# A change to a kernel

A Trainium2 kernel in raw Bass. Each change is traced through the code before it is run; then its result is given, and at the end why.

## The inputs

From the reference program:

~~~python
D_MODEL = 1024
BATCH = 1
SEQ = 512
DEPTH = 1
MEM_LEN = 256
MIX_WIDTH = D_MODEL
GDN_HEADS = 4
GDN_HEAD_DIM = 128
GDN_WIDTH = GDN_HEADS * GDN_HEAD_DIM
CFM_WIDTH = MIX_WIDTH - GDN_WIDTH
GDN_SHORT_CONV = 4
CHUNK = 64
CFM_KERNEL = 31
XATTN_HEADS = 4
XATTN_HEAD_DIM = D_MODEL // XATTN_HEADS
D_FF = 2816
FFN_CONV = 3
EPS = 1e-6
IN_COLS = 4 * GDN_WIDTH + 2 * GDN_HEADS + 2 * CFM_WIDTH
DEPTH_2 = 2
N_A_LAYERS = DEPTH_2 // 2
N_B_LAYERS = DEPTH_2 - N_A_LAYERS
RET_HEADS = 4
RET_QK_DIM = 256
RET_V_DIM = 512
RET_WIDTH = RET_HEADS * RET_V_DIM
RET_QK_WIDTH = RET_HEADS * RET_QK_DIM
RET_CHUNK = 128
ROPE_BASE = 10000.0
SB_HEADS = 8
SB_QK_DIM = 128
SB_V_DIM = 256
SB_QK_WIDTH = SB_HEADS * SB_QK_DIM
SB_WIDTH = SB_HEADS * SB_V_DIM
SB_BLOCK = 128
_drawn_inputs = setup_inputs
def setup_inputs(seed=0):
    out = dict(first_inputs(seed))
    for name, value in second_inputs(seed + 1).items():
        if name != "x":
            out[name + "_2"] = value
    return out
def setup_inputs(seed=0):
    import zlib
    import numpy as np
    out = dict(_drawn_inputs(seed))
    spreads = {}
    factors = {'cfm_ln_b': 3.114,
     'ffn_conv_b': 2.749,
     'ret_norm_post_2': 5.823,
     'kv_norm_2': 6.609,
     'sb_norm_pre_2': 6.175,
     'sb_norm_post_2': 6.991}
    for name, (base, spread) in spreads.items():
        noise = np.random.default_rng([zlib.crc32(name.encode()), seed]).standard_normal(out[name].shape)
        drawn = base * np.exp(spread * noise) if base else spread * noise
        out[name] = __import__('jax').numpy.asarray(drawn.astype(out[name].dtype))
    for name, factor in factors.items():
        out[name] = (out[name] * factor).astype(out[name].dtype)
    return out
~~~

## The kernel

This version passes the check below. Parts that the changes do not touch are left out, as marked.

~~~python
from contextlib import ExitStack
import numpy as np
import concourse.bass as bass
from concourse import mybir
F32 = mybir.dt.float32
F32R = mybir.dt.float32r
ALU = mybir.AluOpType
ACT = mybir.ActivationFunctionType
AXX = mybir.AxisListType.X
T = 512
NB = 4
EPS = 1e-6
# ... lines 13 to 38 left out
    def wait_ge(self, sem, value):
        if self.had.get(sem.name, 0) < value:
            self.had[sem.name] = value
            self.e.wait_ge(sem, value)
# ... lines 43 to 45 left out
    def wait_ge(self, *a, **k):
        return self
    def then_inc(self, *a, **k):
        return self
# ... lines 50 to 58 left out
class Side:
# ... lines 60 to 70 left out
    def ticks(self, n):
        for _ in range(n):
# ... lines 73 to 76 left out
def bc(ap, n):
    return ap.unsqueeze(2).broadcast_to([ap.shape[0], ap.shape[1], n])
def bm(ap, n):
    return ap.unsqueeze(1).broadcast_to([ap.shape[0], n, ap.shape[1]])
# ... lines 81 to 110 left out
def program(nc, A, out):
    root = ExitStack()
    with root:
        def sem(n):
# ... lines 115 to 120 stand in the diff
        SL = [alloc(root, f"sl{i}", [128, SLAB], F32R) for i in range(NSPL)]
        XH = alloc(root, "xh", [128, 8, T], F32R)
        XL = alloc(root, "xl", [128, 8, T], F32R)
        X2HU = alloc(root, "x2hu", [128, 4, T], F32R)
# ... lines 125 to 127 left out
        ONE = alloc(root, "one", [128, 128])
        RB = alloc(root, "rb", [128, T])
        RC = alloc(root, "rc", [128, 16])
        MSQ = alloc(root, "msq", [128, 16])
# ... lines 132 to 140 stand in the diff
        KQ = KM[:].rearrange("p (a b) m -> p a (b m)", b=2)
        VM = QK0[:].rearrange("p a t -> p (a t)").rearrange("p (b c) -> p b c", b=2)
        with ExitStack() as ph:
            XW = [alloc(ph, f"u_x{i}", [128, 1024]) for i in range(4)]
# ... lines 145 to 168 left out
        with ExitStack() as ph:
# ... lines 170 to 172 left out
            SX = alloc(ph, "sx", [128, 16])
        with ExitStack() as ph:
            UP = [alloc(ph, f"up{i}", [128, T + 4]) for i in range(4)]
            UC = [alloc(ph, f"uc{i}", [128, T]) for i in range(4)]
        with ExitStack() as ph:
# ... lines 178 to 192 stand in the diff
        MXH = X2HU[:].rearrange("p k (a t) -> p (k a) t", a=2)
        MXL = X2LU[:].rearrange("p k (a t) -> p (k a) t", a=2)
        ABT = VF[0:8, :]
# ... lines 196 to 204 stand in the diff
        ab = SMV[:, 0:32].rearrange("p (b c) -> p b c", c=8)
        def sv(i, n=16):
            return SMV[:, 32 + i * 16:32 + i * 16 + n]
        def sv3(i):
# ... lines 209 to 211 left out
        def xt(k):
            return (QK0, ACC)[k // 4][:, k % 4, :]
# ... lines 214 to 223 left out
        RR = (slice(0, 64), slice(64, 128))
# ... lines 225 to 241 left out
        d_prm, d_cst, d_wab, d_mem, d_cm, d_ch, d_cs, d_dd, d_sb = (
# ... lines 243 to 246 left out
        hi, lo, used = sig("w_hi"), sig("w_lo"), sig("slab_done")
# ... lines 248 to 265 left out
        rtv, rta, rtm, rtg = sig("ret_vec"), sig("ret_act"), sig("ret_ps"), sig("ret_pool")
        stv, sta, stm = sig("stick_vec"), sig("stick_act"), sig("stick_ps")
        signals = [d_prm, d_cst, d_wab, d_mem, d_cm, d_ch, d_cs, d_dd, d_sb, *d_x, *d_h, *d_w, hi, lo, used, xh, xl,
                   x2h, x2l, sq, sa, cs, ms, pw, dg, rw, rb, zero, hvp, yr, cv, cva, wabh, wabl, lgt, lgp, dcv, dca, vtp, vts,
                   gmm, gdv, gac, ggp, memh, meml, memq, glv, gla, tpd, tpa, tpp, kmv, vma, gtv, gta, lnv, lna, lnp,
                   lnq, onv, onp, onq, ya, yv, hv, axm, axv, axa, ffv, ffa, rtv, rta, rtm, rtg, stv, sta, stm]
        order = weight_order()
        at = {key: j for j, key in enumerate(order)}
# ... lines 274 to 280 left out
        TH = (slice(0, 256), slice(256, 512))
# ... lines 282 to 297 left out
        RVB = ((6, 5, 0, 1), (0, 1, 2, 3), (0, 1, 2, 3), (0, 1, 2, 3))
# ... lines 299 to 303 left out
        def hsq(k):
            return ACC[:, k // 2, TH[k % 2]]
        def tensor_program(e):
            pe = Lane(e)
            bg, fg, side = Side(), Side(), Side()
            rel = [[] for _ in range(8)]
# ... lines 310 to 315 left out
            def three(dst, wh, wl, ah, al, start, stop):
                e.matmul(dst, wh, ah, start=start, stop=False, skip_group_check=True)
                e.matmul(dst, wl, ah, start=False, stop=False, skip_group_check=True)
                return e.matmul(dst, wh, al, start=False, stop=stop, skip_group_check=True)
            def one(dst, a, b, start, stop):
                return e.matmul(dst, a, b, start=start, stop=stop, skip_group_check=True)
            def beat():
                bg.tick()
                fg.tick()
                side.tick()
# ... lines 326 to 395 left out
            def bcast(key, b, n=T):
                pe.wait_ge(*dg[key])
                one(bank(b)[:, 0:n], ONE[:], DG[:, 0:n], True, True).then_inc(*rw(key))
# ... lines 399 to 596 left out
            def mem():
# ... lines 598 to 609 left out
                one(bank(3)[:, 0:256], ONE[:], DG[:, 0:256], True, True).then_inc(*rw("mem"))
# ... lines 611 to 636 left out
            def cfm_norm():
# ... lines 638 to 648 left out
                one(b[:], ONE[:], DG[:], True, True).then_inc(*lnp("mrow"))
# ... lines 650 to 662 left out
                one(b[:], ONE[:], DG[:], True, True).then_inc(*lnp("vrow"))
                rel[5] = [(lnv, ("sc", 3))]
                yield
            def gdn_out(p):
# ... lines 667 to 675 left out
                for h in range(2):
# ... lines 677 to 679 left out
                    one(b[:], ONE[:], DG[:], True, True).then_inc(*onp((p, "row", h)))
# ... lines 681 to 725 left out
            def boundary(b, j0, moving, beats):
                for hf in range(2):
                    c = TH[hf]
                    for k in range(8):
# ... lines 730 to 748 left out
                        for tb in range(2):
                            t = one(PS[4][:, 2 * hf + tb:2 * hf + tb + 1], hsq(k)[:, tb * 128:tb * 128 + 128], ONE[:, 0:1],
# ... lines 751 to 760 left out
            def attend(h):
                Q, Pm = QX[h % 2], PM[h % 2]
                for u in range(2):
# ... lines 764 to 766 left out
                    for v in range(2):
                        c = slice((2 * u + v) * 128, (2 * u + v) * 128 + 128)
# ... lines 769 to 774 left out
                for _ in range(3):
# ... lines 776 to 785 left out
                for et in range(2):
                    B = 4 + et
                    b = bank(B)
                    for mb in range(2):
                        pe.wait_ge(*axa[("pt", h, mb)])
                        pe.wait_ge(*vma[(h // 2, mb)])
                        c = slice(h * 256 + et * 128, h * 256 + et * 128 + 128)
# ... lines 793 to 816 left out
            for part, (a0, b0) in enumerate(FFN):
# ... lines 818 to 837 left out
            def retain(h):
                for s in range(NB):
# ... lines 840 to 842 left out
                    pe.wait_ge(*rtv[("rot", h, 1, 1)])
                    for d_ in range(2):
                        t = one(b[:, 0:n], KR[:, d_, s * 128:s * 128 + 128], QR[:, d_, s * 128:T], d_ == 0, d_ == 1)
                    t.then_inc(*rtm(("s", h, s)))
                    rel[B] = [(rtv, ("sc", h, s))]
                    yield
# ... lines 849 to 859 stand in the diff
                while not gated[h]:
                    yield
                yield
                for et in range(4):
                    B = 4 + et % 2
                    b = bank(B)
                    pe.wait_ge(*rtv[("g", h, 3)])
                    for tb in range(NB):
                        t = e.transpose(b[:, tb * 128:tb * 128 + 128], GR[:, tb, et * 128:et * 128 + 128], IDN[:])
# ... lines 869 to 873 left out
            for h in range(4):
                if h == 0:
                    boundary(3, j, [(X, "b3")] * 3, 2)
                for i in range(4):
                    if h:
                        slab(j + i, X, "b3", at_bank=[i])
                    rel[i] = [(rtv, ("tm", h, i))]
# ... lines 881 to 887 stand in the diff
                    rel[tb] = [(rta, ("g", h, tb))]
                gated[h] = True
                j += 12
                if h % 2:
# ... lines 892 to 901 left out
            def weights(p, h):
                ZZ = ZZS[h]
                for s in range(NB):
# ... lines 905 to 907 left out
                    pe.wait_ge(*stv[("q", p, 1)])
                    t = one(b[:, 0:n], KS[:, h, s * 128:s * 128 + 128], QS[:, h, s * 128:T], True, True)
                    t.then_inc(*stm(("z", p, h, s)))
                    rel[B] = [(stv, ("z", p, h, s))] + ([(sta, ("z", p, h, s))] if n > 128 else [])
# ... lines 912 to 914 left out
                for _ in range(4):
                    yield
                for s in range(NB):
# ... lines 918 to 928 stand in the diff
                        yield
            def values(p, h):
                ZZ = ZZS[h]
                for et in range(2):
# ... lines 933 to 936 left out
                    for s in range(NB):
                        n = (4 - s) * 128
                        pe.wait_ge(*sta[("w", p, h, s)])
                        pe.wait_ge(*(sta if p == 3 and s % 2 else stv)[("v", p, s)])
                        t = one(b[:, T - n:T], VS[:, s, h * 256 + et * 128:h * 256 + et * 128 + 128],
                                ZZ[:, SOFF[s]:SOFF[s] + n], s == 0, s == 3)
                    t.then_inc(*stm(("o", p, h, et)))
                    rel[B] = [(stv, ("o", p, h, et))]
# ... lines 945 to 958 left out
            for p in range(4):
                if p == 0:
                    boundary(4, j, [(X, "b4"), (X, "b4"), (X2, "2b4")], 2)
                for i in range(4):
# ... lines 963 to 966 left out
                    rel[i] = [(stv, ("k" if i < 2 else "q", p, i % 2))]
# ... lines 968 to 977 left out
                for part in ("gv" if p == 3 else "vg"):
                    if part == "v":
                        tokens(j, X, "b4", SVB[p])
                        for tb in range(NB):
                            rel[SVB[p][tb]] = [(sta, ("v", p, tb)) if p == 3 and tb % 2 else (stv, ("v", p, tb))]
                        flow["v"].add(p)
                    else:
                        for kk in range(4):
                            slab(j + kk, X2, "2b4", at_bank=[kk])
                            rel[kk] = [(stv, ("g", p, kk))]
# ... lines 988 to 993 left out
        def scalar_program(e):
# ... lines 995 to 997 left out
            def beat(n=1):
                for _ in range(n):
                    bg.tick()
                    fg.tick()
                    side.tick()
                    gp.tick()
            def ahead(n):
                while st["hi"] < min(n, NS):
# ... lines 1006 to 1009 left out
                    e.activation(SH[j % NSPL][:], RAW[j % NRAW][:], ACT.Copy).then_inc(*hi(j))
# ... lines 1011 to 1027 left out
            def y_rstd(b, hf):
# ... lines 1029 to 1032 left out
                e.activation(YR[:, TH[hf]], PS[7][:, TH[hf]], ACT.Ln, scale=1.0 / 1024, bias=EPB[:]).then_inc(
                    *yr((b, hf, "ln")))
                ac.wait_ge(*yr[(b, hf, "ln")])
                e.activation(YR[:, TH[hf]], YR[:, TH[hf]], ACT.Exp, scale=-0.5).then_inc(*yr((b, hf)))
# ... lines 1037 to 1041 left out
            def tile_hi(b, k, hf, g, dst, s, key, free):
                ac.wait_ge(*hv[(b, k, hf)])
                ac.wait_ge(*free)
                e.activation(dst[:, k, TH[hf]], H[:, k, TH[hf]], ACT.Copy, scale=prm(g[0], g[1] + k)).then_inc(
# ... lines 1046 to 1049 left out
            for k in range(8):
                ac.wait_ge(*d_x[k // 2][k // 2])
                e.activation(XH[:, k, :], xt(k), ACT.Copy, scale=prm("norm_g", k)).then_inc(*xh(("x", k)))
# ... lines 1053 to 1057 left out
                if k == 5:
                    ac.wait_ge(*d_wab["wab"])
                    e.activation(WABH[:], WAB, ACT.Copy).then_inc(*wabh(0))
# ... lines 1061 to 1068 left out
            def decay():
                ac.wait_ge(*dcv["cum"])
                e.activation(sv(5), sv(3), ACT.Exp).then_inc(*dca("eg"))
                ac.wait_ge(*dcv["rest"])
                e.activation(sv(7), sv(7), ACT.Exp).then_inc(*dca("ekd"))
                yield
                yield
                for p in range(2):
                    for h in range(2):
                        ac.wait_ge(*dcv[("diff", p, h)])
                        e.activation(hd(R4[p], h), PS[6 + h][:], ACT.Exp).then_inc(*dca(("ea", p, h)))
# ... lines 1080 to 1084 left out
            def relu_exp(p):
                ac.wait_ge(*dcv[("diff", p, 1)])
                e.activation(UA[p], UA[p], ACT.Relu, scale=-1.0).then_inc(*dca(("relu", p)))
                ac.wait_ge(*dca[("relu", p)])
                e.activation(UA[p], UA[p], ACT.Exp, scale=-1.0).then_inc(*dca(("dec", p)))
            def chain(p):
# ... lines 1091 to 1100 left out
                e.activation(UT[p], PS[KBANK[p][0]][:], ACT.Copy).then_inc(*gac((p, "tl", 0)))
                yield
                for n_ in range(5):
                    yield
                    if n_ < 4:
                        ac.wait_ge(*gmm[(p, "tx", n_)])
                        e.activation(UT[p], PS[KBANK[p][0]][:], ACT.Copy).then_inc(*gac((p, "tl", n_ + 1)))
                    yield
                yield
                for h in range(2):
                    ac.wait_ge(*gmm[(p, "u", h)])
                    e.activation(hd(R3[p], h), PS[KBANK[p][h]][:], ACT.Copy).then_inc(*gac((p, "u", h)))
                yield
                for par in range(2):
                    ac.wait_ge(*gmm[(p, "w", par)])
                    dst = R1[p].rearrange("p (g q c) -> p g q c", q=2, c=64)[:, :, par, :]
                    e.activation(dst, g3(PS[KBANK[p][par]][:]), ACT.Copy).then_inc(*gac((p, "w", par)))
# ... lines 1118 to 1120 left out
                for h in range(2):
                    ac.wait_ge(*gmm[(p, "o", 7)])
                    e.activation(QK[:, h, :], PS[6 + h][:], ACT.Copy).then_inc(*gac((p, "ot", h)))
            def mem():
                for k in range(8):
                    ac.wait_ge(*d_mem["mem"])
                    e.activation(MXH[:, k, :], mt(k), ACT.Copy, scale=prm("mem_g", k)).then_inc(*memh(("m", k)))
# ... lines 1128 to 1134 left out
            def taps_gp(c):
                for j in range(31):
# ... lines 1137 to 1139 left out
                    if j == 0:
                        e.activation(ACC[:, c, :], src, ACT.Identity, scale=w, bias=prm("cb", c)).then_inc(*tpa((c, 0)))
                    else:
# ... lines 1143 to 1149 left out
                        e.activation(tmps[j % 2], src, ACT.Copy, scale=w).then_inc(*tpa((c, j)))
# ... lines 1151 to 1159 left out
            e.activation(LNC[:, 12:16], PRM[:, PCOL["alog"]:PCOL["alog"] + 4], ACT.Exp).then_inc(*dca("ea"))
            e.activation(sv3(0), ab[:, :, 0:4], ACT.Abs).then_inc(*dca("abs"))
            ac.wait_ge(*dca["abs"])
            e.activation(sv(0), sv(0), ACT.Exp, scale=-1.0).then_inc(*dca("exp"))
            ac.wait_ge(*dca["exp"])
            e.activation(sv(0), sv(0), ACT.Ln, bias=1.0).then_inc(*dca("ln"))
# ... lines 1166 to 1198 left out
            def cfm_norm():
                yield
                yield
                for c in range(4):
                    ac.wait_ge(*lnv[("xc", c)])
                    ac.wait_ge(*(lnp[("var", c - 2)] if c >= 2 else onp[(0, "cs")]))
                    e.activation(SQ[c % 2][:], ACC[:, c, :], ACT.Square).then_inc(*lnq(c))
                yield
                yield
            def cfm_tail(c):
                ac.wait_ge(*lnv[("sc", c)])
                e.activation(ACC[:, c, :], ACC[:, c, :], ACT.Silu, bias=prm("lb", c)).then_inc(*lna(c))
                ac.wait_ge(*lna[c])
                ac.wait_ge(*used[39])
                e.activation(X2H[:, 4 + c, :], ACC[:, c, :], ACT.Copy).then_inc(*x2h(("2mix", 4 + c)))
# ... lines 1214 to 1220 left out
            def head_hi(k):
                ac.wait_ge(*onv[(k // 2, "fin", k % 2)])
                e.activation(X2H[:, k, :], GT[:, k, :], ACT.Copy).then_inc(*x2h(("2mix", k)))
            def mem_v(cg, j):
                for tb in range(2):
# ... lines 1226 to 1228 left out
                    e.activation(VM[:, tb, cg * 512:cg * 512 + 512], PS[2 * cg + tb][:],
                                 ACT.Copy, scale=LNC[:, 2 + tb:3 + tb]).then_inc(*vma((cg, tb)))
# ... lines 1231 to 1262 left out
            def y_first(y, b, m, j, bk, src_used=None):
# ... lines 1264 to 1266 left out
                e.activation(Y[:, m, :], PS[bk][:], ACT.Copy).then_inc(*ya((y, m)))
            def y_half(b, m, hf, j, mt=1):
                if b < 3:
# ... lines 1270 to 1272 left out
                    e.activation(Y[:, m, TH[hf]], src, ACT.Copy).then_inc(*ya((f"y{b}", m, hf)))
# ... lines 1274 to 1276 left out
            def boundary(b, j, j0, pres, beats, mt=1):
# ... lines 1278 to 1300 left out
                if j0:
# ... lines 1302 to 1304 left out
                    for _ in range(16):
# ... lines 1306 to 1313 left out
            def attend(h):
                Pm = PM[h % 2]
                for u in range(2):
# ... lines 1317 to 1319 left out
                    for v in range(2):
                        tb = 2 * u + v
                        e.activation(Pm[:, tb, :], PS[4 + u][:, v * 256:v * 256 + 256], ACT.Exp, scale=1.0 / 16,
                                     bias=SX[:, 4 + tb:5 + tb],
                                     accum_out=SX[:, 8 + tb:9 + tb]).then_inc(*axa(("e", h, tb)))
                    yield
                for _ in range(3):
                    yield
                for mb in range(2):
# ... lines 1329 to 1331 left out
                    e.activation(PT[:, mb, :], PS[4 + mb][:], ACT.Copy).then_inc(*axa(("pt", h, mb)))
                yield
                for et in range(2):
                    ac.wait_ge(*axm[("o", h, et)])
                    ac.wait_ge(*used[47])
                    e.activation(X2H[:, 2 * h + et, :], PS[4 + et][:], ACT.Copy).then_inc(*x2h(("2o", 2 * h + et)))
# ... lines 1338 to 1358 left out
            for part, (a0, b0) in enumerate(FFN):
                n = 2 * (b0 - a0)
                src = f"2f{part}"
                def up_act(i, part=part, src=src, j=j):
# ... lines 1363 to 1365 left out
                    else:
                        ac.wait_ge(*ffv[("m", part, i)])
                        ac.wait_ge(*used[j - 1])
                        e.activation(X2H[:, i // 2, :], UC[(i - 1) % 4][:], ACT.Copy).then_inc(*x2h((src, i // 2)))
# ... lines 1370 to 1388 left out
                for m in range(8 if part < 2 else 4):
                    if m >= 3:
                        beat(2)
                        ahead(min(j + m + 5, j + 8) if part == 2 else j + m + 5)
                    if part == 0:
                        y_first("y3", 0, m, j + m, m if m < 3 else m % 4)
                    elif part == 2:
# ... lines 1396 to 1402 stand in the diff
                while not gated[h]:
                    yield
                yield
                for et in range(4):
# ... lines 1407 to 1412 left out
                    e.activation(X2H[:, kk, :], PS[4 + et % 2][:], ACT.Copy).then_inc(*x2h((f"2r{h // 2}", kk)))
# ... lines 1414 to 1417 left out
            for h in range(4):
# ... lines 1419 to 1423 left out
                        beat(2)
                        ahead(j + i + 5)
                bg.drain()
# ... lines 1427 to 1438 stand in the diff
                    beat(2)
                    ahead(j + 8 + g + 5)
                for tb in range(NB):
# ... lines 1442 to 1444 left out
                    e.activation(GR[:, tb, :], PS[tb][:], ACT.Silu, scale=RC[:, tb:tb + 1]).then_inc(*rta(("g", h, tb)))
# ... lines 1446 to 1466 left out
            def weights(p, h):
                ZZ = ZZS[h]
                for s in range(NB):
                    n, o = (4 - s) * 128, SOFF[s]
                    if n > 128:
                        ac.wait_ge(*stm[("z", p, h, s)])
                        ac.wait_ge(*stv[("z", p, h, s)])
                        if p:
                            ac.wait_ge(*stm[("o", p - 1, h, 1)])
                        e.activation(ZZ[:, o + 128:o + n], PS[4 + s % 2][:, 128:n], ACT.Copy).then_inc(
                            *sta(("z", p, h, s)))
                    if s % 2:
                        yield
                flow["z"] += 1
                e.preload_act_table_set("natural_log_exp_and_others")
                ac.wait_ge(*stv[("z", p, h, 3)])
# ... lines 1483 to 1494 stand in the diff
                    ac.wait_ge(*stv[("c", p, h, s)])
                    e.activation(ZZ[:, o:o + n], ZZ[:, o:o + n], ACT.Exp).then_inc(*sta(("w", p, h, s)))
                    if s % 2:
                        yield
            def values(p, h):
                for et in range(2):
# ... lines 1501 to 1503 left out
                    ac.wait_ge(*stv[("o", p, h, et)])
                    if p:
                        ac.wait_ge(*used[at[("sout", 4 * p - 1)]])
                    e.activation(MH[:, kk, :], GS[:, kk, :], ACT.Copy).then_inc(*x2h((f"2s{p}", kk)))
                    yield
            def sout(p):
# ... lines 1510 to 1515 left out
                for n in range(4 if p < 3 else 2):
# ... lines 1517 to 1519 left out
                    for m in range(2):
                        mm = 2 * n + m
                        if p == 0:
                            y_first("y5", 0, mm, j + n, 2 * (n % 2) + m)
                        elif p == 3:
# ... lines 1525 to 1530 stand in the diff
                for i in range(4):
                    if p:
                        beat(2)
# ... lines 1534 to 1546 left out
                for part in ("gv" if p == 3 else "vg"):
                    for i in range(4):
                        beat(2)
                        ahead(j + i + (4 if p == 3 and part == "v" and i == 3 else 5))
                        if part == "g":
                            ac.wait_ge(*stv[("g", p, i)])
                            e.activation(GS[:, i, :], GS[:, i, :], ACT.Silu).then_inc(*sta(("g", p, i)))
                            flow["g"].add((p, i))
                    if part == "v":
                        if p == 3:
                            for tb in (1, 3):
                                ac.wait_ge(*used[j + 3 if tb == 3 else (j + 3, tb)])
                                ac.wait_ge(*stm[("o", p - 1, 1, 1)])
                                e.activation(VS[:, tb, :], PS[SVB[p][tb]][:], ACT.Copy,
                                             scale=RC[:, tb:tb + 1]).then_inc(*sta(("v", p, tb)))
# ... lines 1562 to 1568 left out
        def vector_program(e):
# ... lines 1570 to 1572 left out
            def beat(n=1, taps=1):
                for _ in range(n):
                    bg.tick()
                    fg.tick()
                    side.tick()
                    tp.ticks(taps)
            def low(n):
                while st["lo"] < min(n, NS):
                    j = st["lo"]
                    ve.wait_ge(*hi[j])
                    e.tensor_tensor(SL[j % NSPL][:], RAW[j % NRAW][:], SH[j % NSPL][:].bitcast(F32),
                                    ALU.subtract).then_inc(*lo(j))
# ... lines 1585 to 1590 left out
            def rstd_diag(key):
                ve.wait_ge(*pw[key])
                diag(DG[:], NB, RC[:, 0:NB]).then_inc(*dg(key))
# ... lines 1594 to 1599 left out
            for k in range(8):
                ve.wait_ge(*xh[("x", k)])
                e.scalar_tensor_tensor(XL[:, k, :], xt(k), prm("norm_g", k), XH[:, k, :].bitcast(F32), ALU.mult,
                                       ALU.subtract).then_inc(*xl(("x", k)))
                if k == 2:
                    low(4)
                if k == 5:
                    ve.wait_ge(*wabh[0])
                    e.tensor_tensor(WABL[:], WAB, WABH[:].bitcast(F32), ALU.subtract).then_inc(*wabl(0))
# ... lines 1609 to 1626 left out
            def decay():
# ... lines 1628 to 1630 left out
                e.tensor_tensor(sv(7), sv(4), sv(3), ALU.subtract).then_inc(*dcv("rest"))
# ... lines 1632 to 1648 left out
            def chain(p):
# ... lines 1650 to 1716 left out
                for n in range(8):
# ... lines 1718 to 1720 left out
                    e.tensor_tensor(VN[R, :, tb, :], U4[R, :, tb, :],
                                    A_[R, 0:256].rearrange("p (h c) -> p h c", h=2), ALU.subtract).then_inc(
# ... lines 1723 to 1733 left out
            def mem():
                for k in range(8):
                    ve.wait_ge(*memh[("m", k)])
                    e.scalar_tensor_tensor(MXL[:, k, :], mt(k), prm("mem_g", k), MXH[:, k, :].bitcast(F32), ALU.mult,
                                           ALU.subtract).then_inc(*meml(("m", k)))
# ... lines 1739 to 1749 left out
            def taps(c):
                for q in range(31):
                    w = prm("cw", c * 31 + q)
                    src = CP[:, c, 2 + q:2 + q + T]
                    if q == 0:
# ... lines 1755 to 1757 left out
                        e.tensor_scalar(ACC[:, c, :], src, w, prm("cb", c), ALU.mult, ALU.add).then_inc(*tpd((c, q)))
                    else:
                        ve.wait_ge(*tpd[(c, q - 1)])
                        e.scalar_tensor_tensor(ACC[:, c, :], src, w, ACC[:, c, :], ALU.mult, ALU.add).then_inc(
# ... lines 1762 to 1900 left out
            for c in range(4):
                ve.wait_ge(*lnp["vrow"])
                e.scalar_tensor_tensor(ACC[:, c, :], ACC[:, c, :], prm("lg", c), PS[5][:], ALU.mult,
                                       ALU.mult).then_inc(*lnv(("sc", c)))
            for k in WOUT_K:
                if k >= 4:
                    ve.wait_ge(*x2h[("2mix", k)])
                    e.tensor_tensor(X2L[:, k, :], ACC[:, k - 4, :], X2H[:, k, :].bitcast(F32), ALU.subtract).then_inc(
# ... lines 1909 to 1929 left out
            def boundary(b, j, j0, gpost, pres, beats):
# ... lines 1931 to 1935 left out
                def second(k, hf):
                    c = TH[hf]
                    ve.wait_ge(*hv[(b, k, hf)])
                    for g, hi_, lo_, s, s2, key in pres:
                        ve.wait_ge(*s[(key, k, hf)])
                        e.scalar_tensor_tensor(lo_[:, k, c], H[:, k, c], prm(g[0], g[1] + k), hi_[:, k, c].bitcast(F32),
                                               ALU.mult, ALU.subtract).then_inc(*s2((key, k, hf)))
# ... lines 1943 to 1978 left out
            def attend(h):
# ... lines 1980 to 1996 left out
                for et in range(2):
                    kk = 2 * h + et
                    ve.wait_ge(*x2h[("2o", kk)])
                    e.tensor_tensor(X2L[:, kk, :], PS[4 + et][:], X2H[:, kk, :].bitcast(F32), ALU.subtract).then_inc(
# ... lines 2001 to 2032 left out
            def late_lo():
                for part, i in late:
                    ve.wait_ge(*x2h[(f"2f{part}", i // 2)])
                    e.tensor_tensor(X2L[:, i // 2, :], UC[(i - 1) % 4][:], X2H[:, i // 2, :].bitcast(F32),
                                    ALU.subtract).then_inc(*x2l((f"2f{part}", i // 2)))
# ... lines 2038 to 2069 left out
            for part, (a0, b0) in enumerate(FFN):
# ... lines 2071 to 2103 left out
            def rot(h, q):
# ... lines 2105 to 2109 left out
                ve.wait_ge(*rtv[("tm", h, 2 * q + 1)])
                e.tensor_tensor(dst[:, 0, :], TM[0][:], cos, ALU.mult)
                e.tensor_tensor(TM[2][:], TM[1][:], sin, ALU.mult).then_inc(*rtv(("s0", h, q)))
                ve.wait_ge(*rtv[("s0", h, q)])
                e.tensor_tensor(dst[:, 0, :], dst[:, 0, :], TM[2][:], ALU.subtract).then_inc(*rtv(("rot", h, q, 0)))
                e.tensor_tensor(dst[:, 1, :], TM[0][:], sin, ALU.mult)
                ve.wait_ge(*rtv[("rot", h, q, 0)])
                e.tensor_tensor(TM[2][:], TM[1][:], cos, ALU.mult).then_inc(*rtv(("s1", h, q)))
                ve.wait_ge(*rtv[("s1", h, q)])
                e.tensor_tensor(dst[:, 1, :], dst[:, 1, :], TM[2][:], ALU.add).then_inc(*rtv(("rot", h, q, 1)))
            def rqk(h, i, j):
# ... lines 2121 to 2129 stand in the diff
                    ve.wait_ge(*rtm[("s", h, s)])
# ... lines 2131 to 2139 stand in the diff
                    e.bn_stats(BN[:, tb, 0:6], b[:]).then_inc(*rtv(("b1", h, tb)))
                    ve.wait_ge(*rtv[("b1", h, tb)])
                    e.bn_aggr(BN[:, tb, 6:8], BN[:, tb, 0:6]).then_inc(*rtv(("b2", h, tb)))
                    ve.wait_ge(*rtv[("b2", h, tb)])
# ... lines 2144 to 2149 stand in the diff
                                    ALU.mult).then_inc(*rtv(("n", h, tb)))
                while not gated[h]:
                    yield
                for tb in range(NB):
                    ve.wait_ge(*rta[("g", h, tb)])
                    ve.wait_ge(*rtv[("n", h, tb)])
                    e.tensor_tensor(GR[:, tb, :], GR[:, tb, :], SQB[tb][:], ALU.mult).then_inc(*rtv(("g", h, tb)))
                yield
                for et in range(4):
# ... lines 2159 to 2161 left out
                    e.tensor_tensor(X2L[:, kk, :], PS[4 + et % 2][:], X2H[:, kk, :].bitcast(F32),
                                    ALU.subtract).then_inc(*x2l((src, kk)))
# ... lines 2164 to 2166 left out
            for h in range(4):
# ... lines 2168 to 2172 left out
                        beat(2)
                    rqk(h, i, j)
                    low(j + i + 4)
                bg.drain()
# ... lines 2177 to 2189 stand in the diff
                    low(j + 8 + g + 4)
                    beat(2)
                gated[h] = True
                j += 12
# ... lines 2194 to 2208 left out
            def weights(p, h):
                ZZ = ZZS[h]
                for s in range(NB):
                    o = SOFF[s]
                    ve.wait_ge(*stm[("z", p, h, s)])
                    ve.wait_ge(*d_sb["low"])
                    if p:
                        ve.wait_ge(*stm[("o", p - 1, h, 1)])
                    e.tensor_tensor(ZZ[:, o:o + 128], PS[4 + s % 2][:, 0:128], BIG[:], ALU.min).then_inc(
                        *stv(("z", p, h, s)))
                    if s % 2:
                        yield
                flow["z"] += 1
# ... lines 2222 to 2233 stand in the diff
                        yield
            def values(p, h):
                for et in range(2):
                    kk = 2 * h + et
# ... lines 2238 to 2240 left out
                    ve.wait_ge(*sta[("g", p, kk)])
                    e.tensor_tensor(GS[:, kk, :], GS[:, kk, :], PS[6 + et][:], ALU.mult).then_inc(
                        *stv(("o", p, h, et)))
                    ve.wait_ge(*stv[("o", p, h, et)])
                    ve.wait_ge(*x2h[(f"2s{p}", kk)])
                    e.tensor_tensor(ML[:, kk, :], GS[:, kk, :], MH[:, kk, :].bitcast(F32), ALU.subtract).then_inc(
# ... lines 2247 to 2265 left out
            for p in range(4):
# ... lines 2267 to 2270 left out
                for i in range(4):
# ... lines 2272 to 2278 left out
                    if i < 2:
                        e.tensor_tensor(KS[:, i, :], PS[i][:], RB[:], ALU.mult).then_inc(*stv(("k", p, i)))
                    else:
                        e.scalar_tensor_tensor(QS[:, i - 2, :], PS[i][:], 128.0 ** -0.5, RB[:], ALU.mult,
                                               ALU.mult).then_inc(*stv(("q", p, i - 2)))
# ... lines 2284 to 2294 left out
                for part in ("gv" if p == 3 else "vg"):
                    if part == "v":
# ... lines 2297 to 2299 left out
                        for tb in range(NB):
                            if p < 3 or tb % 2 == 0:
# ... lines 2302 to 2304 left out
                                e.tensor_scalar(VS[:, tb, :], PS[SVB[p][tb]][:], RC[:, tb:tb + 1], None,
                                                ALU.mult).then_inc(*stv(("v", p, tb)))
# ... lines 2307 to 2310 left out
                    else:
                        for kk in range(4):
# ... lines 2313 to 2316 left out
                            e.tensor_tensor(GS[:, kk, :], PS[kk][:], RB[:], ALU.mult).then_inc(*stv(("g", p, kk)))
# ... lines 2318 to 2339 left out
        def pool_program(e):
            po = Lane(e)
            bg, fg, side, gp = Side(), Side(), Side(), Side()
            def beat(n=1):
                for _ in range(n):
                    bg.tick()
                    fg.tick()
                    side.tick()
                    gp.tick()
            def power(dst, src, n):
                return e.tensor_tensor(dst, src, NH[:, 0:n], ALU.pow)
            def rstd(key):
                po.wait_ge(*ms[key])
                power(RC[:, 0:NB], MSQ[:, 0:NB], NB).then_inc(*pw(key))
# ... lines 2354 to 2410 left out
            def taps(c):
                yield
                for q in range(1, 31):
# ... lines 2414 to 2416 left out
                    e.tensor_tensor(ACC[:, c, :], ACC[:, c, :], gpb[("tmp", c, q)], ALU.add).then_inc(*tpp((c, q)))
# ... lines 2418 to 2441 left out
            def cfm_norm():
# ... lines 2443 to 2445 left out
                power(LNC[:, 8:12], LNC[:, 4:8], 4).then_inc(*pw("ln"))
# ... lines 2447 to 2543 left out
        def _(e):
            tensor_program(e)
        @block.scalar
        def _(e):
            scalar_program(e)
        @block.vector
        def _(e):
            vector_program(e)
        @block.gpsimd
        def _(e):
            pool_program(e)
        @block.sync
        def _(e):
# ... lines 2557 to 2638 left out
~~~

## The check

Each version is built for the chip and then run in the instruction-level simulator with its race detector on. The run must end, and the outputs must be finite and agree with the reference within bounds. A version can fail by a data race, a semaphore race, a deadlock, NaN or inf, wrong values, a read of memory that it has not written, or a refusal by the build. The simulator fills memory that was never written with NaN and refuses most reads of bytes that still belong to an earlier tile.

## Change 1, to the kernel above

~~~diff
--- before.py
+++ after.py
@@ -115,6 +115,9 @@
             return root.enter_context(nc.semaphore(n))
         def alloc(stack, name, shape, dt=F32):
             return stack.enter_context(nc.sbuf_tensor(name, shape, dt))
+        def under(name, shape, dt):
+            with ExitStack() as ph:
+                return alloc(ph, name, shape, dt)
         PS = [root.enter_context(nc.psum_tensor(f"ps{i}", [128, 512], F32)) for i in range(8)]
         RAW = [alloc(root, f"raw{i}", [128, SLAB]) for i in range(NRAW)]
         SH = [alloc(root, f"sh{i}", [128, SLAB], F32R) for i in range(NSPL)]
@@ -132,9 +135,11 @@
         NH = alloc(root, "nh", [128, 16])
         PH = alloc(root, "ph", [128, 8])
         EPB = alloc(root, "epb", [128, 1])
+        SPLIT = under("split", [128, 1280], F32R)
         SQ = [alloc(root, f"sq{i}", [128, T]) for i in range(2)]
         DG = alloc(root, "dg", [128, T])
         SA = DG
+        VH = under("vh", [128, 4, T], F32R)
         QK0 = alloc(root, "qk0", [128, 4, T])
         ACC = alloc(root, "acc", [128, 4, T])
         KM = alloc(root, "km", [128, 8, 256])
@@ -178,15 +183,20 @@
             CS = alloc(ph, "cs", [128, 2, T])
             DD = alloc(ph, "dd", [128, T])
             TM = [alloc(ph, f"tm{i}", [128, T]) for i in range(3)]
+            SCL = under("scl", [128, 1280], F32R)
             SC = alloc(ph, "sc", [128, 1280])
+            VL = alloc(ph, "vl", [128, NB, T], F32R)
             BN = alloc(ph, "bn", [128, NB, 10])
-            SQB = [alloc(ph, f"sqb{i}", [128, T]) for i in range(4)]
+            SQB = TM + [alloc(ph, "sqb", [128, T])]
         with ExitStack() as ph:
             MH = alloc(ph, "mh", [128, 4, T], F32R)
             ML = alloc(ph, "ml", [128, 4, T], F32R)
             ZZS = [alloc(ph, f"zz{i}", [128, 1280]) for i in range(2)]
+            SPL = under("spl", [128, 1280], F32R)
             SP = alloc(ph, "sp", [128, 1280])
+            ONR = alloc(ph, "onr", [128, 128], F32R)
             BIG = alloc(ph, "big", [128, 128])
+            LWR = under("lwr", [128, 128], F32R)
             LOW = alloc(ph, "low", [128, 128])
         MRB = CM[:].rearrange("p a b -> p (a b)")
         QKS = (QK0, QK1)
@@ -196,9 +206,10 @@
         G16 = DG[0:16, 0:128]
         MSQR = [CP[:, 3, 32 + 256 * i:288 + 256 * i] for i in range(2)]
         SOFF = [0, 512, 896, 1152]
+        LONG = slice(0, SOFF[3])
         QR, KR = KQ[:, 0:2, :], KQ[:, 2:4, :]
         KS, QS = KQ[:, 0:2, :], KQ[:, 2:4, :]
-        VR, GR = QK0, ACC
+        GR = ACC
         VS, GS = QK0, ACC
         TRI, BLK = CM[:, 0, :], CM[:, 1, :]
         csh = {n: CH[:, i, :] for i, n in enumerate(CSH)}
@@ -849,11 +860,11 @@
                 for tb in range(NB):
                     B = 6 + tb % 2
                     b = bank(B)
-                    pe.wait_ge(*rtv[("sc", h, 3)])
+                    pe.wait_ge(*rtv[("sl", h, 3)])
                     for s in range(tb + 1):
-                        pe.wait_ge(*(rtv[("v", h, s)] if s % 2 else rta[("v", h, s)]))
-                        o = SOFF[s] + (tb - s) * 128
-                        t = one(b[:], SC[:, o:o + 128], VR[:, s, :], s == 0, s == tb)
+                        pe.wait_ge(*rtv[("v", h, s)])
+                        c = slice(SOFF[s] + (tb - s) * 128, SOFF[s] + (tb - s) * 128 + 128)
+                        t = three(b[:], SPLIT[:, c], SCL[:, c], VH[:, s, :], VL[:, s, :], s == 0, s == tb)
                     t.then_inc(*rtm(("o", h, tb)))
                     rel[B] = [(rtv, ("n", h, tb))]
                     yield
@@ -881,7 +892,7 @@
                 bg.drain()
                 tokens(j + 4, X, "b3", RVB[h])
                 for tb in range(NB):
-                    rel[RVB[h][tb]] = [(rtv, ("v", h, tb)) if tb % 2 else (rta, ("v", h, tb))]
+                    rel[RVB[h][tb]] = [(rtv, ("v", h, tb))]
                 bg.add(retain(h))
                 tokens(j + 8, X, "b3", (0, 1, 2, 3))
                 for tb in range(NB):
@@ -918,11 +929,14 @@
                     n = (4 - s) * 128
                     B = 4 + s % 2
                     b = bank(B)
-                    pe.wait_ge(*stv[("sp", p, h)])
-                    pe.wait_ge(*d_sb["low"])
-                    for q in range(s, NB):
-                        m = (4 - q) * 128
-                        t = one(b[:, n - m:n], LOW[:] if q == s else ONE[:], SP[:, SOFF[q]:SOFF[q] + m], q == s, q == 3)
+                    pe.wait_ge(*sta["lwr"])
+                    for i, part in enumerate((SPLIT, SPL)):
+                        pe.wait_ge(*(stv[("sl", p, h)] if i else sta[("sh", p, h)]))
+                        for q in range(s, 3):
+                            m = (4 - q) * 128
+                            one(b[:, n - m:n], LWR[:] if q == s else ONR[:], part[:, SOFF[q]:SOFF[q] + m],
+                                i == 0 and q == s, False)
+                    t = one(b[:, n - 128:n], LWR[:].bitcast(F32) if s == 3 else ONE[:], SP[:, SOFF[3]:], s == 3, True)
                     t.then_inc(*stm(("c", p, h, s)))
                     rel[B] = [(stv, ("c", p, h, s))]
                     if s % 2:
@@ -1396,7 +1410,10 @@
                         y_square(3, m, Y[:, m, :], yv[("y3", 2, m)])
                 j += 8
             def retain(h):
-                for _ in range(NB):
+                for s in range(NB):
+                    c = slice(SOFF[s], SOFF[s] + (4 - s) * 128)
+                    ac.wait_ge(*rtv[("sc", h, s)])
+                    e.activation(SPLIT[:, c], SC[:, c], ACT.Copy).then_inc(*rta(("sh", h, s)))
                     yield
                 for _ in range(NB):
                     yield
@@ -1427,12 +1444,13 @@
                 for g in range(3):
                     beat(2)
                     ahead(j + 4 + g + 5)
-                for tb in (0, 2):
-                    ac.wait_ge(*used[(j + 7, tb)])
+                for tb in range(NB):
+                    ac.wait_ge(*used[j + 7 if tb == 3 else (j + 7, tb)])
                     if h:
                         ac.wait_ge(*rtm[("o", h - 1, 3)])
-                    e.activation(VR[:, tb, :], PS[RVB[h][tb]][:], ACT.Copy, scale=RC[:, tb:tb + 1]).then_inc(*rta(("v", h, tb)))
-                    beat()
+                    e.activation(VH[:, tb, :], PS[RVB[h][tb]][:], ACT.Copy, scale=RC[:, tb:tb + 1]).then_inc(*rta(("v", h, tb)))
+                    if tb % 2:
+                        beat()
                 ahead(j + 12)
                 bg.add(retain(h))
                 for g in range(3):
@@ -1483,12 +1501,16 @@
                 ac.wait_ge(*sta[("z", p, h, 2)])
                 if h or p:
                     ac.wait_ge(*stm[("c", p if h else p - 1, 0 if h else 1, 3)])
-                e.activation(SP[:], ZZ[:], ACT.Abs).then_inc(*sta(("abs", p, h)))
+                F = SP[:]
+                e.activation(F, ZZ[:], ACT.Abs).then_inc(*sta(("abs", p, h)))
                 ac.wait_ge(*sta[("abs", p, h)])
-                e.activation(SP[:], SP[:], ACT.Exp, scale=-1.0).then_inc(*sta(("exp", p, h)))
+                e.activation(F, F, ACT.Exp, scale=-1.0).then_inc(*sta(("exp", p, h)))
                 ac.wait_ge(*sta[("exp", p, h)])
-                e.activation(SP[:], SP[:], ACT.Ln, bias=1.0).then_inc(*sta(("ln", p, h)))
-                for _ in range(4):
+                e.activation(F, F, ACT.Ln, bias=1.0).then_inc(*sta(("ln", p, h)))
+                yield
+                ac.wait_ge(*stv[("sp", p, h)])
+                e.activation(SPLIT[:, LONG], SP[:, LONG], ACT.Copy).then_inc(*sta(("sh", p, h)))
+                for _ in range(3):
                     yield
                 for s in range(NB):
                     n, o = (4 - s) * 128, SOFF[s]
@@ -1525,6 +1547,9 @@
                             y_square(5, mm, Y[:, mm, :], yv[("y5", 3, mm)])
             for p in range(4):
                 if p == 0:
+                    ac.wait_ge(*d_sb["low"])
+                    e.activation(ONR[:], ONE[:], ACT.Copy)
+                    e.activation(LWR[:], LOW[:], ACT.Copy).then_inc(*sta("lwr"))
                     rg_end = used[at[("rg", 15)]]
                     boundary(4, j - 8, j, [(("kvn", 0), XH, xh, "b4", (rg_end, rg_end)),
                                            (("spre", 0), X2H, x2h, "2b4", (used[fin(j - 8, 7, 0)], used[j - 1]))], 2)
@@ -2121,9 +2146,16 @@
                 ve.wait_ge(*used[j + i])
                 if h or i >= 2:
                     ve.wait_ge(*rtv[("rot", h if i >= 2 else h - 1, 0 if i >= 2 else 1, 1)])
+                if h:
+                    ve.wait_ge(*rtv[("g", h - 1, 3)])
                 e.tensor_tensor(TM[i % 2][:], PS[i][:], RB[:], ALU.mult).then_inc(*rtv(("tm", h, i)))
                 if i % 2:
                     rot(h, i // 2)
+            def score_lo(h, s):
+                c = slice(SOFF[s], SOFF[s] + (4 - s) * 128)
+                ve.wait_ge(*rta[("sh", h, s)])
+                e.tensor_tensor(SCL[:, c], SC[:, c], SPLIT[:, c].bitcast(F32), ALU.subtract).then_inc(
+                    *rtv(("sl", h, s)))
             def retain(h):
                 for s in range(NB):
                     n = (4 - s) * 128
@@ -2131,9 +2163,12 @@
                     ve.wait_ge(*d_dd[h])
                     if h:
                         ve.wait_ge(*rtm[("o", h - 1, 3)])
-                    e.tensor_tensor(SC[:, SOFF[s]:SOFF[s] + n], PS[4 + s % 2][:, 0:n], DD[:, 0:n], ALU.mult).then_inc(
-                        *rtv(("sc", h, s)))
-                    yield
+                    e.tensor_tensor(SC[:, SOFF[s]:SOFF[s] + n], PS[4 + s % 2][:, 0:n], DD[:, 0:n],
+                                    ALU.mult).then_inc(*rtv(("sc", h, s)))
+                    if s:
+                        score_lo(h, s - 1)
+                    yield
+                score_lo(h, 3)
                 for tb in range(NB):
                     b = PS[6 + tb % 2]
                     ve.wait_ge(*rtm[("o", h, tb)])
@@ -2144,6 +2179,7 @@
                     e.tensor_scalar(BN[:, tb, 9:10], BN[:, tb, 7:8], EPS, None, ALU.add).then_inc(*rtv(("b3", h, tb)))
                     yield
                     ve.wait_ge(*rtg[(h, tb)])
+                    ve.wait_ge(*rtv[("rot", h, 1, 1)])
                     if h:
                         ve.wait_ge(*rtv[("g", h - 1, tb)])
                     e.tensor_scalar(SQB[tb][:], b[:], BN[:, tb, 6:7], BN[:, tb, 8:9], ALU.subtract,
@@ -2177,13 +2213,15 @@
                 for g in range(3):
                     beat(2)
                     low(j + 4 + g + 4)
-                for tb in (1, 3):
-                    ve.wait_ge(*used[j + 7 if tb == 3 else (j + 7, tb)])
+                for tb in range(NB):
+                    ve.wait_ge(*rta[("v", h, tb)])
                     if h:
                         ve.wait_ge(*rtm[("o", h - 1, 3)])
-                    e.tensor_scalar(VR[:, tb, :], PS[RVB[h][tb]][:], RC[:, tb:tb + 1], None, ALU.mult).then_inc(
+                    e.scalar_tensor_tensor(VL[:, tb, :], PS[RVB[h][tb]][:], RC[:, tb:tb + 1],
+                                           VH[:, tb, :].bitcast(F32), ALU.mult, ALU.subtract).then_inc(
                         *rtv(("v", h, tb)))
-                    beat()
+                    if tb % 2:
+                        beat()
                 low(j + 11)
                 bg.add(retain(h))
                 for g in range(4):
@@ -2222,12 +2260,15 @@
                 ve.wait_ge(*sta[("ln", p, h)])
                 ve.wait_ge(*stv[("z", p, h, 3)])
                 e.scalar_tensor_tensor(SP[:], ZZ[:], 0.0, SP[:], ALU.max, ALU.add).then_inc(*stv(("sp", p, h)))
-                for _ in range(4):
+                yield
+                ve.wait_ge(*sta[("sh", p, h)])
+                e.tensor_tensor(SPL[:, LONG], SP[:, LONG], SPLIT[:, LONG].bitcast(F32),
+                                ALU.subtract).then_inc(*stv(("sl", p, h)))
+                for _ in range(3):
                     yield
                 for s in range(NB):
                     n, o = (4 - s) * 128, SOFF[s]
                     ve.wait_ge(*stm[("c", p, h, s)])
-                    ve.wait_ge(*stv[("sp", p, h)])
                     e.tensor_tensor(ZZ[:, o:o + n], ZZ[:, o:o + n], PS[4 + s % 2][:, 0:n], ALU.subtract).then_inc(
                         *stv(("c", p, h, s)))
                     if s % 2:
~~~

### Trace

1. The hunks in order.
- `under` allocates in a closed stack, so the next allocations reuse the bytes. `SPLIT` (5120 B) lies over `SQ` (4096 B) and the first 1024 B of `DG`. `VH` (8192 B) lies over `QK0`.
- Retention phase: `SCL` lies over `SC`, `VL` is new, and `SQB` becomes `TM` plus one tensor. Stick phase: `SPL` over `SP`, `ONR` new, `LWR` over `LOW`.
- `LONG` is 0:1152; `VR` goes.
- PE `retain` uses `three`, with waits on `sl` and `v`; the `RVB` releases all move to `rtv`.
- PE `weights`: split matmuls, with an fp32 tail.
- ACT: `sh` copies, all four `VH` copies, `sh` in `weights`, and `ONR`/`LWR` copies.
- Vector: a `g` wait in `rqk`, `score_lo`, a `rot` wait before `SQB`, `VL`, and `sl` in `weights`.

2. Space. Retention: CS 0-4096, DD to 6144, TM to 12288, SC to 17408, VL to 25600, BN to 25760, sqb to 27808. Stick: MH 8192, ML 16384, ZZ 26624, SP 31744, ONR 32256, BIG 32768, LOW 33280. The largest printed phase grows by 512 B and the root by nothing. The root total cannot be formed from the printed lines.

3. Does `SPLIT` destroy live `SQ` or `DG` data in retention? The first write is `sh(0,0)`, which waits `rtv sc(0,0)`, itself behind PE `s(0,0)`. PE issues that after boundary 3's broadcast and sums, and the skill page on TensorE states that matmuls complete in program order. `SQ`/`DG` are written again only once the y4 tile being squared is complete, which needs the output matmuls behind `o(3,3)`. In the stick phase, `sh(0,0)` follows `stm z`, behind boundary 4's PE reads. `y_square(5)` follows complete y5 tiles, behind the last `c`. Where `y_square` writes is left out, but both candidate buffers are ordered this way.

4. In-place `SCL`. For s=0 (columns 0:512), vector writes SC, ACT reads it into SPLIT and raises `sh`, and vector waits `sh` and then writes SCL over the same elements. PE waits `sl(h,3)`, the vector's last of four, so every `sh` has also landed. For h=1, `sc(1,0)` waits `o(0,3)`, and ACT's SPLIT write waits `sc(1,0)`. For s=3 the slice is 1152:1280. The write-after-read cases are closed.

5. Does the `score_lo` chain block? After `bg.add`, the vector program per g is `low(j+12+g)` and two ticks. g=0: sc0; sc1, lo0. g=1: sc2, lo1; sc3, lo2. g=2: lo3, then `o(h,0)`. ACT: g=0 sh0, sh1, `ahead(j+13)`; g=1 sh2, sh3, `ahead(j+14)`. Each sc(s) is issued before the lo(s-1) that waits, so ACT gets what it needs. PE `o(h,0)` now needs sl3, which sits after `low(j+14)` and so after hi(j+13), which needs slab j+13-NSPL used. The opening `low(4)` at k==2 precedes XL 3..7, which slab 0 needs, so NSPL is at least 4 and the slab needed is at most j+9. With two PE ticks per slab, `o(h,0)` is the fifth tick, in slab j+10. The ticks inside `tokens` are left out; the printed lines show no cycle.

6. `SQB` over `TM`. Is `rqk(h,0)` waiting for `g(h-1,3)` before the vector issues it? Retain ticks: 1-4 are sc; 5 is lo3 and tb0 stats; 6, 7 and 8 each write one n and the next stats; eight ticks end with `gated`. Tick 9 writes n3 and the four g products. The next head's `beat(2)` stands ahead of `rqk(h, i, j)`, so ticks 9 and 10 come first. Its condition is left out, but its indent puts it under a test inside the i loop, and the added wait agrees with it running for h>0. The n write waits `rot(h,1,1)`, behind the last TM reads. Both directions are covered.

7. Values. For h=0, tb=0, ACT waits `used[(j+7,0)]`, writes VH and raises `rta v`; vector waits that, reads the same PSUM bank 6 and VH, and writes VL. The two engines therefore never meet in one bank. `rel` waits `rtv v`, after both readers. `three(b, SPLIT, SCL, VH, VL)` gives SPLIT·VH + SCL·VH + SPLIT·VL: the right hi/lo pairing, start at s==0, stop at s==tb. VH over QK0 replaces the same bytes `VR` used, with the same `o(h-1,3)` wait. VL's bytes under earlier phases are behind PE work by the same `used` wait. Two beats remain, as before.

8. Stick sums, s=0: hi for q=0,1,2 with m=512,384,256, then lo for the same, then fp32 q=3 on columns 384:512, stop. Start only on the first. For s=2: columns 0:256 hi and lo, then 128:256 fp32. For s=3 the loops are empty and LWR viewed as F32 starts and stops. SPL covers 0:1152, so SP[1152:1280] keeps its fp32 values. `sl` waits `sh`, `sh` waits `sp`, PE waits both. The next abs waits the previous `c(...,3)`, which protects SP and SPLIT.

9. Ticks in `weights`: vector is sp, yield, sl, three yields; ACT is ln, yield, sh, three yields. Both keep four yields before the subtraction and exp. sp(k) already needs ln(k); sh(k+1) needs sp(k), and sl(k+1) needs sh(k+1). That closes where the two programs tick together, as the old chain also required.

10. ONR and LWR. ACT writes ONR without an increment, then LWR with one. The ScalarE queue is strict FIFO by the Trainium skill's PSUM page, and PE waits the later increment before reading either. LOW arrives through `d_sb["low"]`, which ACT waits; BIG is read by vector under its own wait. The mask and ones survive rounding if they are 0/1. The load's own guard in the sync program is left out; a load held until after boundary 4 would stall ACT's new wait, but no printed line says so. BIG and LOW lie above 27808, clear of retention tensors.

11. Stick tensors over the moved VL, BN and sqb: ZZ writes wait `stm z`, which PE issues behind its own wait for vector's last `g(3,3)`; ACT's SP write waits `stv z`. PE's VL reads precede z. Closed.

12. Weighing: the riskiest new accesses are the TM/SQB sharing, closed by `ve.wait_ge(*rtv[("g", h - 1, 3)])` and its counterpart on `rot`, and SPLIT over SQ/DG, closed by the `sc` and `z` chains. The residue is a stall through the early `low` wait or unseen beat counts. No printed line gives a failure, so a pass is expected.

Verdict before the run: it passes the check (chance of passing: 79 in 100).

### Result

The version passed the check.

## Why change 1 passed

A near version read memory that it had not written, or went out of bounds:

~~~text
RuntimeError: Attempt to read data for sbuf tensor big (id: 106) accessed memory that's potentially conflicting with
  - lwr (line 117, 
~~~

From that version to this one:

~~~diff
--- before.py
+++ after.py
@@ -196,6 +196,6 @@
             SP = alloc(ph, "sp", [128, 1280])
             ONR = alloc(ph, "onr", [128, 128], F32R)
+            BIG = alloc(ph, "big", [128, 128])
             LWR = under("lwr", [128, 128], F32R)
-            BIG = alloc(ph, "big", [128, 128])
             LOW = alloc(ph, "low", [128, 128])
         MRB = CM[:].rearrange("p a b -> p (a b)")
@@ -937,5 +937,5 @@
                             one(b[:, n - m:n], LWR[:] if q == s else ONR[:], part[:, SOFF[q]:SOFF[q] + m],
                                 i == 0 and q == s, False)
-                    t = one(b[:, n - 128:n], LOW[:] if s == 3 else ONE[:], SP[:, SOFF[3]:], s == 3, True)
+                    t = one(b[:, n - 128:n], LWR[:].bitcast(F32) if s == 3 else ONE[:], SP[:, SOFF[3]:], s == 3, True)
                     t.then_inc(*stm(("c", p, h, s)))
                     rel[B] = [(stv, ("c", p, h, s))]
~~~

The rule, from the message and the code: a tensor made by `under(...)` gives its bytes back at once, so the next allocation lies on it, and the simulator refuses most reads through one name of bytes last written through the other.

In the near version the next allocation after `LWR = under("lwr", ...)` was `BIG`. ScalarE wrote `LWR`, so it overwrote `BIG`, and a read of `big` was refused as conflicting with `lwr`. The message does not name the reader; it is likely VectorE's `e.tensor_tensor(ZZ[:, o:o + 128], PS[4 + s % 2][:, 0:128], BIG[:], ALU.min)`.

Here `BIG` is allocated first and `LOW` follows `LWR`. `e.activation(LWR[:], LOW[:], ACT.Copy)` converts the matrix in place, after `d_sb["low"]`, and is the last printed read of `LOW`. The fp32 tail would have been the next such read; it now takes `LWR[:].bitcast(F32) if s == 3`. PE waits `sta["lwr"]` before any of these reads. Keeping `LOW[:]` in that tail under the new layout would likely bring the same refusal, with the names changed (not run).

The trace in hindsight. Step 10 comes nearest to the decisive point: it closes the arrival of `LOW`, the PE wait and the place of `BIG` above 27808. Steps 1 and 8 add that `LWR` lies over `LOW` and that the tail reads "LWR viewed as F32". No step asks who reads `LOW` after the in-place copy, or states that `BIG` is clear of `LWR`, so the closest risk is closed only in pieces.

Steps 3, 5, 6 and 10 rest partly on left-out lines: where `y_square` writes, the ticks in `tokens`, the condition before `beat(2)`, and the load's guard. The pass settles the stall doubts of steps 5 and 10 for the simulator. Step 10 also leans on queue order for `ONR`, which carries no increment; the pass settles nothing there for the chip.

To carry over. When a tensor is laid under the next allocation, check which tensor the allocation order puts on its bytes, and that after the in-place write every read of those bytes goes through the new name until they are written again through the old one.
